# A change to a kernel

A Trainium2 kernel in Tile for eight cores. Each change is traced through the code before it is run; then its result is given, and at the end why.

## The inputs

From the reference program:

~~~python
D_MODEL = 1024
BATCH = 1
SEQ = 512
DEPTH = 1
D_BRANCH = 512
N_BRANCHES = 3
EPS = 1e-6
GMLP_CHUNK = 128
GMLP_GROUPS = 4
GMLP_GDIM = D_BRANCH // GMLP_GROUPS
GLA_HEADS = 4
GLA_DK = D_BRANCH // 2 // GLA_HEADS
GLA_DV = D_BRANCH // GLA_HEADS
GLA_GATE_RANK = 16
GLA_GATE_TAU = 16.0
GLA_CHUNK = 64
DSA_HEADS = 4
DSA_HDIM = D_BRANCH // DSA_HEADS
DSA_IDX_HEADS = 4
DSA_IDX_DIM = 64
DSA_QBLOCK = 128
DSA_TOPK_MAX = 256
N_BUCKETS = 32
MAX_DISTANCE = 128
N_GROUPS = 4
EXPERTS_PER_GROUP = 4
N_EXPERTS = N_GROUPS * EXPERTS_PER_GROUP
D_EXPERT = 256
TOPK_IN_GROUP = 2
IN_SIZES = (
    D_BRANCH, D_BRANCH,
    GLA_HEADS * GLA_DK, GLA_HEADS * GLA_DK,
    GLA_HEADS * GLA_DV, GLA_HEADS * GLA_DV,
    GLA_GATE_RANK,
    DSA_HEADS * DSA_HDIM, DSA_HEADS * DSA_HDIM, DSA_HEADS * DSA_HDIM,
    DSA_IDX_HEADS * DSA_IDX_DIM, DSA_IDX_DIM, DSA_IDX_HEADS,
    N_BRANCHES * D_MODEL,
)
N_IN = sum(IN_SIZES)
kernel_name = "hybrid_gmlp_gla_dsa_hier_moe"
~~~

## The kernel

This version passes the check below. Parts that the changes do not touch are left out, as marked.

~~~python
import math
import numpy as np
import ml_dtypes
import concourse.bass as bass
from concourse import mybir
AF = mybir.ActivationFunctionType
OP = mybir.AluOpType
AX = mybir.AxisListType
F32, F16, BF, I32 = mybir.dt.float32, mybir.dt.float16, mybir.dt.bfloat16, mybir.dt.int32
G8 = [list(range(8))]
EPS = 1e-6
NEG = -1e30
# ... lines 13 to 21 left out
def _consts():
    p = np.arange(128)
    ident = np.eye(128, dtype=np.float32)
    tri = (p[:, None] <= p[None, :]).astype(np.float32)
# ... lines 26 to 37 left out
def _bucket_onehot():
# ... lines 39 to 44 left out
    large = np.minimum(large, 31)
    b = np.where(n < 16, n, large)
    oh = np.zeros((33, 1024), np.float32)
# ... lines 48 to 50 left out
def _causal():
    r = np.arange(8)[:, None, None, None]
    hf = np.arange(2)[None, :, None, None]
    q = np.arange(64)[None, None, :, None]
    k = np.arange(256)[None, None, None, :]
    m = np.where(hf * 256 + k <= r * 64 + q, 0.0, NEG)
    return m.reshape(8, 128, 256).astype(ml_dtypes.bfloat16)
def kernel(tc, ins, outs):
    nc = tc.nc
    V, S, P = nc.vector, nc.scalar, nc.gpsimd
    class _Pinned:
        def __init__(self, eng):
            self._eng = eng
# ... lines 64 to 70 stand in the diff
    pid = nc.partition_id()
    c = pid // 2
    j = pid % 2
    con_d = nc.inline_tensor(_consts(), name="con_d")
    oh_d = nc.inline_tensor(_bucket_onehot(), name="oh_d")
    cm_d = nc.inline_tensor(_causal(), name="cm_d")
    sel_np = np.zeros((8, 16, 2, 128), np.float16)
# ... lines 78 to 81 left out
    lt_np = np.broadcast_to(np.tril(np.ones((4, 4), np.float32), -1), (64, 4, 4)).copy()
    lt_d = nc.inline_tensor(lt_np, name="lt_d")
    hf_np = np.zeros((128, 1), np.float32)
    hf_np[64:] = 1.0
    hf_d = nc.inline_tensor(hf_np, name="hf_d")
    w_in = ins["w_in"][0]
    w_mod = ins["w_mod"][0]
    wk = w_in.rearrange("(k p) n -> p k n", p=128)
    wmk = w_mod.rearrange("(p k) n -> p k n", p=128)
    with (
        tc.sbuf_pool(name="sb", bufs=1) as sb_,
        tc.sbuf_pool(name="wk2", bufs=2) as s2,
# ... lines 94 to 96 left out
        tc.tile_pool(name="dr", bufs=1, space=bass.MemoryType.DRAM) as dr,
    ):
        shared = {}
        for grp in (
            ("wqkv", "wouA", "evo0"),
            ("wgl", "wouB", "evo1"),
            ("widx", "wge"),
            ("wuv", "wue"),
            ("evkv", "wde"),
            ("wm2", "evh"),
            ("evyab", "yT0"),
            ("evyc", "yT1"),
            ("evhT", "evy0"),
            ("wga", "evy1"),
            ("wm1", "act"),
# ... lines 112 to 118 stand in the diff
            ("mtm", "h2g"),
        ):
            for nm in grp:
                shared[nm] = "sh_" + grp[0]
        class _SB:
            def tile(self, shape, dt, name):
                if name in shared:
                    return sb_.tile(shape, dt, name=name, tag=shared[name])
                return sb_.tile(shape, dt, name=name)
        sb = _SB()
        def mm(name, shape=(128, 512)):
            return pmm.tile(list(shape), F32, name=name, tag="mm")
        def tp(shape, dt, name):
            return ptp.tile(shape, dt, name=name, tag="tp")
        def sm(shape, name, dt=F32):
            return psm.tile(shape, dt, name=name, tag="sm")
        def bcast(dst, src, pattern, kind="repeat", stream=None):
            red = kind == "reduce"
            with tc.collective(replica_groups=G8, shared_outs=[dst], shared_ins=[src] if red else [], sems=1, stream=stream) as cc:
                (rv,) = cc.sems
                kw = dict(op=OP.add) if red else {}
                inc = cc.remote_dma_broadcast_einops(dst, src, remote_sem=rv, **{kind: pattern}, **kw)
                return cc.wait_inc(rv, inc, acquire=[dst], acquire_for_writing=[src] if red else [])
        def table_set(name):
            tc.keep_in_program_order(S.preload_act_table_set(name))
        def load(dst, src, parts=2, eng=D):
            n = dst.shape[1]
            step = n // parts
            for i in range(parts):
                eng.dma_start(out=dst[:, i * step:(i + 1) * step], in_=src[:, i * step:(i + 1) * step])
# ... lines 149 to 160 stand in the diff
        xb = sb.tile([128, 1024], BF, name="xb")
        D.dma_start(out=xb[:], in_=ins["x"][0])
        eps_t = sb.tile([128, 1], F32, name="eps_t")
        V.memset(eps_t[:], EPS)
        onesb = sb.tile([1, 128], BF, name="onesb")
        V.memset(onesb[:], 1.0)
        ones32 = sb.tile([128, 128], F32, name="ones32")
        P.memset(ones32[:], 1.0)
        idb = con[:, 0, :]
        tri = con[:, 1, :]
        adg = con[:, 4, :]
        ehl = con[:, 5:7, :]
        def rstd_act(ssq, n, name):
            r = sb.tile(list(ssq.shape), F32, name=name)
            Sp.activation(r[:], ssq, AF.Ln, bias=eps_t[0:ssq.shape[0], :], scale=1.0 / n)
            Sp.activation(r[:], r[:], AF.Exp, scale=-0.5)
            return r[:]
        cex = sb.tile([128, 8], F32, name="cex")
        Vp.tensor_scalar(cex[:], cb_[:], -80.0, None, OP.max)
        Sp.activation(cex[:], cex[:], AF.Exp, scale=-1.0)
        Vp.tensor_scalar(cex[:], cex[:], 1.0, None, OP.add)
        Vp.reciprocal(cex[:], cex[:])
        cact = sb.tile([128, 8], F32, name="cact")
        Vp.tensor_tensor(cact[:], cex[:], cb_[:], OP.mult)
        chl = sb.tile([128, 8, 2], F16, name="chl")
        Vp.tensor_copy(chl[:, :, 0], cact[:])
        Vp.tensor_tensor(chl[:, :, 1], cact[:], chl[:, :, 0], OP.subtract)
        sso_ = sb.tile([64, 1], F32, name="sso_")
        xsq = sb.tile([128, 1024], F32, name="xsq")
        Sp.activation(xsq[0:64, :], xo[:], AF.Square, accum_out=sso_[:])
        r0 = rstd_act(sso_[:], 1024, "r0")
# ... lines 192 to 205 stand in the diff
        held = D.dma_start(out=widx[:, :, 320:388], in_=wk[:, :, 4368:4436])
        tc.add_manual_dep(held.ins, mod1_ins.ins.name, mybir.DependencyInfo(mybir.DependencyClass.Sync, mybir.DependencyReason.DATA), reason="behind mod1")
        D.dma_start(out=widx[:, :, 256:320], in_=wk[:, :, 4368:4432])
        load(widx[:, :, 0:256], wk[:, :, 4112:4368], 2)
        cmask = sb.tile([128, 256], BF, name="cmask")
        D.dma_start(out=cmask[:], in_=cm_d[bass.ds(pid, 1), :, :].rearrange("a p k -> (a p) k"))
        rowb = sb.tile([13, 128], BF, name="rowb")
        D.dma_start(out=rowb[0:8, :], in_=ins["g_norm2"][0].rearrange("(k p) -> k p", p=128))
# ... lines 214 to 219 stand in the diff
        D.dma_start(out=wgl[:, :, 768:784], in_=wk[:, :, 2560:2576])
        w2g = sb.tile([17, 128], BF, name="w2g")
        D.dma_start(out=w2g[0:16, :], in_=ins["gla_w_gate2"][0][:, bass.ds(j * 128, 128)])
        D.dma_start(out=w2g[16:17, :], in_=ins["gla_b_gate"][:, bass.ds(j * 128, 128)])
        relb = sb.tile([33, 4], BF, name="relb")
        V.memset(relb[:], 1.0)
# ... lines 226 to 234 stand in the diff
        D.dma_start(out=hfc[:], in_=hf_d[:, :])
        idh = sb.tile([128, 128], F16, name="idh")
        P.tensor_copy(idh[:], idb)
        u16 = sb.tile([128, 128], F32, name="u16")
# ... lines 239 to 251 stand in the diff
        Vp.tensor_tensor(m1[:], ev1[:].rearrange("p a b -> p (a b)"), bmc[:, 0:16], OP.add)
        gs1 = sb.tile([128, 8], F32, name="gs1")
        Vp.scalar_tensor_tensor(gs1[:], m1[:, 8:16], 1.0, g1c, OP.add, OP.mult)
# ... lines 255 to 265 stand in the diff
        ikp = sm([128, 64], "ikp")
        for t, hx in enumerate((hoh, hol)):
            for k in range(8):
                T.matmul(ikp[:], lhsT=widx[:, k, 256:384], rhs=hx[:, k, :], start=t == 0 and k == 0, stop=t == 1 and k == 7)
        ikm = sb.tile([128, 2, 64], F16, name="ikm")
        Vp.tensor_copy(ikm[:, 0, :], ikp[:])
        Vp.tensor_tensor(ikm[:, 1, :], ikp[:], ikm[:, 0, :], OP.subtract)
        evik = sb.tile([128, 8, 2, 64], F16, name="evik")
        ik_mark = bcast(evik[:], ikm[:], "R p a f -> S p R a f", stream="ik")
        iqp = sm([128, 2, 64], "iqp")
        for h in range(2):
            for t, hx in enumerate((hoh, hol)):
                for k in range(8):
                    T.matmul(iqp[:, h, :], lhsT=widx[:, k, h * 128:(h + 1) * 128], rhs=hx[:, k, :], start=t == 0 and k == 0, stop=t == 1 and k == 7)
        iqh = sb.tile([128, 2, 64], F16, name="iqh")
        iql = sb.tile([128, 2, 64], F16, name="iql")
        Vp.tensor_copy(iqh[:], iqp[:])
        Vp.tensor_tensor(iql[:], iqp[:], iqh[:], OP.subtract)
        wps = sm([128, 4], "wps")
        for x in range(2):
            for t, hx in enumerate((hoh, hol)):
                for k in range(8):
# ... lines 288 to 296 stand in the diff
        xn = sb.tile([128, 8, 128], F32, name="xn")
        Vp.tensor_scalar(xn[:].rearrange("p k f -> p (k f)"), xb[:], r1, None, OP.mult)
        score = sb.tile([128, 256], F32, name="score")
        for h in range(4):
            rp = mm("rawp%d" % h, (128, 256))
# ... lines 302 to 309 left out
            rl = s2.tile([128, 256], F32, name="rl", tag="s1k")
            Sp.activation(rl[:], rp[:], AF.Relu)
            Vp.scalar_tensor_tensor(score[:], rl[:], iw[:, h:h + 1], cmask[:] if h == 0 else score[:], OP.mult, OP.add)
        xps = []
        for h in range(2):
            t = mm("xps%d" % h)[:].rearrange("p (a b) -> p a b", a=4)
            for k in range(4):
                T.transpose(t[:, k, :], xn[:, h * 4 + k, :], ident32)
            xps.append(t)
# ... lines 319 to 330 stand in the diff
            yi = sb.tile(shp, I32, name=name)
            V.tensor_scalar(yi[:], a[:].bitcast(I32), -0.5, float(0x5F3759DF), OP.mult, OP.add)
            y = yi[:].bitcast(F32)
# ... lines 334 to 343 stand in the diff
            for k in range(8):
                T.matmul(gqk[:, t * 128:(t + 1) * 128], lhsT=wgl[:, k, t * 128:(t + 1) * 128], rhs=hT[:, k, :], start=k == 0, stop=k == 7)
        gq = sb.tile([128, 128], F32, name="gq")
# ... lines 347 to 353 stand in the diff
        T.matmul(zps[:], lhsT=gaT[:], rhs=w2g[:], start=True, stop=True)
        gd = dr.tile([4, 1024], BF, name="gd")
        grow = sb.tile([4, 1024], BF, name="grow")
        for i in range(2):
# ... lines 358 to 364 stand in the diff
        load(wuv[:, :, 512:768], wk[:, :, bass.ds(j * 256, 256)], 2)
        wsr = sb.tile([128, 2, 128], BF, name="wsr")
        D.dma_start(out=wsr[:], in_=ins["gmlp_w_s"][0][bass.ds(j * 2, 2)].rearrange("g t s -> t g s"))
        bsr = sb.tile([1, 2, 128], BF, name="bsr")
        D.dma_start(out=bsr[:], in_=ins["gmlp_b_s"][:, bass.ds(j * 2, 2), :])
        lnr = sb.tile([128, 2, 256], BF, name="lnr")
        D.dma_start(out=lnr[:, 0, :], in_=ins["gmlp_ln_g"][0, bass.ds(j * 256, 256)].partition_broadcast(128))
# ... lines 372 to 377 stand in the diff
            src = bass.AP(gap.tensor, gap.offset + 448 + h * 1024 - pid * 64, [[1, 64], [1, 512]])
            D.dma_start(out=bias[64 * (h % 2):64 * (h % 2) + 64, h // 2, :], in_=src)
        wga = sb.tile([128, 3, 8, 128], BF, name="wga")
        for n in range(3):
            load(wga[:, n], wk[:, :, bass.ds(pid * 128 + 4436 + 1024 * n, 128)], 2)
        wbr = sb.tile([128, 3, 4, 128], BF, name="wbr")
        for n in range(3):
            D.dma_start(out=wbr[:, n], in_=ins["w_branch"][0][n].rearrange("(k p) d -> p k d", p=128)[:, :, bass.ds(pid * 128, 128)])
        wr = sb.tile([128, 8, 20], BF, name="wr")
        D.dma_start(out=wr[:, :, 0:4], in_=ins["w_group"][0].rearrange("(k p) n -> p k n", p=128))
        D.dma_start(out=wr[:, :, 4:20], in_=ins["w_router"][0].rearrange("(k p) n -> p k n", p=128))
        br = sb.tile([1, 20], BF, name="br")
        D.dma_start(out=br[:, 0:4], in_=ins["b_group"])
        D.dma_start(out=br[:, 4:20], in_=ins["b_router"])
        ltc = sb.tile([64, 4, 4], F32, name="ltc")
        D.dma_start(out=ltc[:], in_=lt_d[:, :, :])
        sel = sb.tile([16, 2, 128], F16, name="sel")
# ... lines 395 to 408 stand in the diff
        for i in range(4):
            S.activation(qsq[:], qkp[:, i * 128:(i + 1) * 128], AF.Square, accum_out=ss4[:, i:i + 1])
# ... lines 411 to 417 stand in the diff
        S.activation(zl[:], za[:], AF.Exp, scale=-1.0)
        S.activation(zl[:], zl[:], AF.Ln, bias=1.0)
        zr = sb.tile([128, 128], F32, name="zr")
        S.activation(zr[:], zps[:], AF.Relu, scale=-1.0)
        bps = sm([128, 128], "bps")
# ... lines 423 to 425 left out
        S.copy(B[:], bps[:])
        Bn = sb.tile([128, 2, 64], F32, name="Bn")
        S.activation(Bn[:].rearrange("p a b -> p (a b)"), B[:], AF.Copy, scale=-1.0)
        QQ = sb.tile([128, 2, 128], F32, name="QQ")
        KK = sb.tile([128, 2, 128], F32, name="KK")
# ... lines 431 to 437 stand in the diff
            S.activation(QQ[:, 0, cs], B[:, cs], AF.Exp, bias=Bn[:, x, 31:32])
        S.activation(Kh, B[:], AF.Exp, scale=-1.0, bias=B[:, 127:128])
        S.activation(Kx[:], B[:, 0:64], AF.Exp, scale=-1.0, bias=B[:, 63:64])
        S.activation(Qe, B[:], AF.Exp)
        S.activation(Qx[:], B[:, 64:128], AF.Exp, bias=Bn[:, 0, 63:64])
# ... lines 443 to 452 stand in the diff
        S.activation(kvm[:, 0:2, :], qtp[:, 0:2, :], AF.Copy, scale=qks[:])
# ... lines 454 to 466 stand in the diff
        S.copy(khs[:], khp[:])
        vps2 = mm("vps2")
        for k in range(8):
            T.matmul(vps2[:], lhsT=hT[:, k, :], rhs=wuv[:, k, 0:512], start=k == 0, stop=k == 7)
        stp = sm([128, 256], "stp")
        T.matmul(stp[:], lhsT=khs[:], rhs=gv[:], start=True, stop=True)
        S.copy(st[0:64, 0:128], stp[0:64, 0:128])
        S.copy(st[64:128, 0:128], stp[64:128, 128:256])
# ... lines 475 to 489 stand in the diff
                T.matmul(ups[:, g * 128:(g + 1) * 128], lhsT=wuv[:, k, 512 + g * 128:512 + (g + 1) * 128], rhs=hT[:, k, :], start=k == 0, stop=k == 7)
        wst = tp([128, 2, 128], BF, "wst")
# ... lines 492 to 498 stand in the diff
            load(w, ins["w_out"][0].rearrange("(k p) d -> p k d", p=128)[:, 4 * i:4 * i + 4, :], 4)
            wous.append(w)
        wge = sb.tile([128, 2, 8, 256], BF, name="wge")
        wue = sb.tile([128, 2, 8, 256], BF, name="wue")
        for e in range(2):
            load(wge[:, e], ins["w_exp_gate"][0, e].rearrange("(k p) f -> p k f", p=128), 2)
            load(wue[:, e], ins["w_exp_up"][0, e].rearrange("(k p) f -> p k f", p=128), 2)
        bgc = sb.tile([128, 3], F32, name="bgc")
        V.tensor_scalar(bgc[:], cols[:, 66:69], 0.5, None, OP.mult)
        gt = sb.tile([128, 3, 512], F16, name="gt")
        def gate(n):
            gp = mm("gatep%d" % n)
            for k in range(8):
                T.matmul(gp[:], lhsT=wga[:, n, k, :], rhs=evhT[:, :, k, :], start=k == 0, stop=k == 7)
            Sp.activation(gt[:, n, :], gp[:], AF.Tanh, scale=0.5, bias=bgc[:, n:n + 1])
        vg = sb.tile([128, 512], F32, name="vg")
# ... lines 515 to 572 stand in the diff
        qs = sb.tile([128, 4, 64], F16, name="qs")
        S.copy(qs[:], qs1[:].rearrange("p a b f -> p (a b) f")[:, :, bass.ds(j * 64, 64)])
        lps = []
        for hp in range(2):
            lp = mm("lp%d" % hp)
            T.matmul(lp[:], lhsT=adg, rhs=bias[:, hp, :], start=True, stop=False)
            for i in range(2):
                T.matmul(lp[64 * i:64 * i + 64, :], lhsT=qs[:, 2 * hp + i, :], rhs=evkv[:, hp:8:2, 2 + i, :], start=False, stop=False)
            lps.append(lp)
# ... lines 582 to 604 stand in the diff
            T.matmul(ops[:, h * 128:(h + 1) * 128], lhsT=AT[:, h, :], rhs=gv[:, h, :], start=False, stop=h == 1)
        sso = sb.tile([128, 2], F32, name="sso")
# ... lines 607 to 648 stand in the diff
        xrp = tp([128, 8, 64], BF, "xrp")
        for k in range(8):
            T.transpose(xrp[:, k, :], xo[:, k * 128:(k + 1) * 128], idb[0:64, 0:64])
        xr = sb.tile([128, 8, 64], F32, name="xr")
        S.copy(xr[:], xrp[:])
        m2p = sm([128, 4, 2], "m2p")
        for i in range(4):
            for k in range(8):
                T.matmul(m2p[:, i, :], lhsT=wm2[:, k, i * 128:(i + 1) * 128], rhs=chl[:, k, :], start=k == 0, stop=k == 7)
        md2 = sb.tile([128, 4], F32, name="md2")
        V.tensor_reduce(md2[:], m2p[:], AX.X, OP.add)
# ... lines 660 to 666 stand in the diff
            up = mm("up%d" % n)
            for k in range(4):
                T.matmul(up[:], lhsT=wbr[:, n, k, :], rhs=evyab[:, k // 2:8:2, 2 * n + k % 2, :], start=k == 0, stop=k == 3)
            V.scalar_tensor_tensor(mac[:] if n == 0 else mtm[:], gt[:, n, :], 1.0, up[:], OP.add, OP.mult)
        V.tensor_tensor(mac[:], mac[:], mtm[:], OP.add)
        S.mul(mac[:], mac[:], 0.5)
        m2 = sb.tile([128, 32], F32, name="m2")
        V.tensor_tensor(m2[:], ev2[:].rearrange("p a b -> p (a b)"), bmc[:, 16:48], OP.add)
        gt1, sh2, gt2 = m2[:, 0:8], m2[:, 8:16], m2[:, 24:32]
        gs2 = sb.tile([128, 8], F32, name="gs2")
        V.scalar_tensor_tensor(gs2[:], m2[:, 16:24], 1.0, g2c, OP.add, OP.mult)
        wr32 = sb.tile([128, 8, 20], F32, name="wr32")
        S.copy(wr32[:], wr[:])
        brp = sm([1, 20], "brp")
# ... lines 681 to 685 left out
        upc = mm("upc")
        for k in range(4):
            T.matmul(upc[:], lhsT=wbr[:, 2, k, :], rhs=evyc[:, :, k, :], start=k == 0, stop=k == 3)
        mrg = sb.tile([128, 512], F32, name="mrg")
        mT = sb.tile([128, 8, 64], F16, name="mT")
        V.scalar_tensor_tensor(mrg[:], gt[:, 2, :], 1.0, upc[:], OP.add, OP.mult)
# ... lines 692 to 697 stand in the diff
        x1g = sb.tile([128, 8, 64], F32, name="x1g")
        rbp = sm([128, 64], "rbp")
        for d in range(8):
            for k in range(8):
                T.matmul(otp[:, d, :], lhsT=wous[k // 4][:, k % 4, d * 128:(d + 1) * 128], rhs=mto[:, k, :], start=k == 0, stop=k == 7)
        for d in range(8):
            V.scalar_tensor_tensor(x1T[:, d, :], otp[:, d, :], gt1[:, d:d + 1], xr[:, d, :], OP.mult, OP.add)
            S.activation(sq2[:, d, :], x1T[:, d, :], AF.Square)
        for d in range(8):
            T.matmul(rbp[:], lhsT=ones32[:], rhs=sq2[:, d, :], start=d == 0, stop=d == 7)
        V.tensor_tensor(x1g[:], x1T[:], gs2[:].unsqueeze(2).to_broadcast([128, 8, 64]), OP.mult)
        rB = rstd_act(rbp[:], 1024, "rB")
        h2g = sb.tile([128, 8, 64], F32, name="h2g")
        V.tensor_tensor(h2g[:], x1g[:], rB.unsqueeze(1).to_broadcast([128, 8, 64]), OP.mult)
        h2T = sb.tile([128, 8, 64], F16, name="h2T")
        V.tensor_tensor(h2T[:], h2g[:], sh2.unsqueeze(2).to_broadcast([128, 8, 64]), OP.add)
        evh = sb.tile([128, 8, 8, 64], F16, name="evh")
        bcast(evh[:], h2T[:], "R p k t -> S p R k t", stream="h2")
        rtp = sm([64, 20], "rtp")
# ... lines 717 to 821 left out
~~~

## The check

Each version is built for the chip and then run in the instruction-level simulator with its race detector on. The run must end, and the outputs must be finite and agree with the reference within bounds. A version can fail by a data race, a semaphore race, a deadlock, NaN or inf, wrong values, a read of memory that it has not written, or a refusal by the build. The simulator fills memory that was never written with NaN and refuses most reads of bytes that still belong to an earlier tile. Tile gives a tile its slot at its first write; tiles of one tag take their slots in the order in which the code first writes them, while other ready work may be reordered; a deadlock over slots is found when the kernel is built.

## Change 1, to the kernel above

~~~diff
--- before.py
+++ after.py
@@ -64,7 +64,7 @@
         def __getattr__(self, op):
             call = getattr(self._eng, op)
             return lambda *a, **k: tc.keep_in_program_order(call(*a, **k))
-    T, Vp, Sp, D = _Pinned(nc.tensor), _Pinned(nc.vector), _Pinned(nc.scalar), _Pinned(nc.sync)
+    T, Vp, Sp, Pp, D = _Pinned(nc.tensor), _Pinned(nc.vector), _Pinned(nc.scalar), _Pinned(nc.gpsimd), _Pinned(nc.sync)
     outs = [o[:, :, :] for o in outs]
     ins = {k: v[tuple(slice(None) for _ in v.shape)] for k, v in ins.items()}
     out = outs[0]
@@ -112,7 +112,6 @@
             ("xsq", "evst"),
             ("xn", "gt"),
             ("xb", "stj"),
-            ("xno", "sall"),
             ("h32", "mrg"),
             ("vg", "sq2"),
             ("qkn", "x1g"),
@@ -149,12 +148,12 @@
         S.preload_act_table_set("natural_log_exp_and_others")
         cb_ = sb.tile([128, 8], BF, name="cb_")
         D.dma_start(out=cb_[:], in_=ins["c"][0].rearrange("(p k) -> p k", p=128))
+        xo = sb.tile([64, 1024], BF, name="xo")
+        Sp.dma_start(out=xo[:], in_=ins["x"][0, bass.ds(j * 64, 64), :])
         con = sb.tile([128, 7, 128], BF, name="con")
         Sp.dma_start(out=con[:], in_=con_d[:, :].rearrange("p (a b) -> p a b", a=7))
-        xo = sb.tile([64, 1024], BF, name="xo")
         wm1 = sb.tile([128, 8, 256], BF, name="wm1")
         load(wm1, wmk[:, :, bass.ds(pid * 256, 256)], 2)
-        Sp.dma_start(out=xo[:], in_=ins["x"][0, bass.ds(j * 64, 64), :])
         rows = sb.tile([56, 128], BF, name="rows")
         D.dma_start(out=rows[0:48, :], in_=ins["b_mod"][0].rearrange("(k p) -> k p", p=128))
         D.dma_start(out=rows[48:56, :], in_=ins["g_norm1"][0].rearrange("(k p) -> k p", p=128))
@@ -192,14 +191,27 @@
         id32 = sb.tile([128, 128], F32, name="id32")
         Vp.tensor_copy(id32[:], idb)
         ident32 = id32[:]
+        xop = tp([128, 8, 64], BF, "xop")
+        for k in range(8):
+            T.transpose(xop[:, k, :], xo[:, k * 128:(k + 1) * 128], idb[0:64, 0:64])
         mps = sm([128, 2, 2], "mps")
         for i in range(2):
             for k in range(8):
                 T.matmul(mps[:, i, :], lhsT=wm1[:, k, i * 128:(i + 1) * 128], rhs=chl[:, k, :], start=k == 0, stop=k == 7)
         mod1 = sb.tile([128, 2], F32, name="mod1")
         mod1_ins = Vp.tensor_reduce(mod1[:], mps[:], AX.X, OP.add)
-        xno = sb.tile([64, 8, 128], F32, name="xno")
-        Vp.tensor_scalar(xno[:].rearrange("p k f -> p (k f)"), xo[:], r0, None, OP.mult)
+        vps = tp([128, 72], BF, "vps")
+        T.transpose(vps[:, 0:56], rows[0:56, :], con[0:56, 0, 0:56])
+        cols = sb.tile([128, 69], F32, name="cols")
+        Vp.tensor_copy(cols[:, 0:56], vps[:, 0:56])
+        dg0 = sb.tile([64, 64], F32, name="dg0")
+        Vp.tensor_scalar(dg0[:], ident32[0:64, 0:64], r0, None, OP.mult)
+        r0p = sm([128, 64], "r0p")
+        T.matmul(r0p[:], lhsT=ones32[0:64, :], rhs=dg0[:], start=True, stop=True)
+        r0s = sb.tile([128, 64], F32, name="r0s")
+        Sp.copy(r0s[:], r0p[:])
+        xs = sb.tile([128, 8, 64], F32, name="xs")
+        Vp.tensor_tensor(xs[:], xop[:], r0s[:].unsqueeze(1).to_broadcast([128, 8, 64]), OP.mult)
         ev1 = sb.tile([128, 8, 2], F32, name="ev1")
         bcast(ev1[:], mod1[:], "R p f -> S p R f", stream="m1")
         widx = sb.tile([128, 8, 388], BF, name="widx")
@@ -214,6 +226,10 @@
         D.dma_start(out=rowb[8:9, :], in_=ins["dsa_qnorm_g"])
         D.dma_start(out=rowb[9:10, :], in_=ins["dsa_knorm_g"])
         D.dma_start(out=rowb[10:13, :], in_=ins["b_branch_gate"][0][:, bass.ds(pid * 128, 128)])
+        wqkv = sb.tile([128, 8, 3, 256], BF, name="wqkv")
+        for h in range(2):
+            for i, o in enumerate((2576, 3088, 3600)):
+                D.dma_start(out=wqkv[:, 4 * h:4 * h + 4, i, :], in_=wk[:, 4 * h:4 * h + 4, bass.ds(j * 256 + o, 256)])
         wgl = sb.tile([128, 8, 784], BF, name="wgl")
         load(wgl[:, :, 0:128], wk[:, :, bass.ds(j * 128 + 1024, 128)], 2)
         load(wgl[:, :, 128:256], wk[:, :, bass.ds(j * 128 + 1280, 128)], 2)
@@ -226,9 +242,6 @@
         D.dma_start(out=relb[0:32, :], in_=ins["rel_bias"])
         oh = sb.tile([33, 1024], BF, name="oh")
         D.dma_start(out=oh[:], in_=oh_d[:, :])
-        wqkv = sb.tile([128, 8, 3, 256], BF, name="wqkv")
-        for i, o in enumerate((2576, 3088, 3600)):
-            load(wqkv[:, :, i, :], wk[:, :, bass.ds(j * 256 + o, 256)], 2)
         load(wgl[:, :, 256:512], wk[:, :, bass.ds(j * 256 + 1536, 256)], 2)
         load(wgl[:, :, 512:768], wk[:, :, bass.ds(j * 256 + 2048, 256)], 2)
         hfc = sb.tile([128, 1], F32, name="hfc")
@@ -239,13 +252,6 @@
         P.tensor_copy(u16[:], con[:, 2, :])
         swp = sb.tile([128, 128], F32, name="swp")
         P.tensor_copy(swp[:], con[:, 3, :])
-        xpo = tp([128, 8, 64], F32, "xpo")
-        for k in range(8):
-            T.transpose(xpo[:, k, :], xno[:, k, :], ident32[0:64, 0:64])
-        vps = tp([128, 72], BF, "vps")
-        T.transpose(vps[:, 0:56], rows[0:56, :], con[0:56, 0, 0:56])
-        cols = sb.tile([128, 69], F32, name="cols")
-        Vp.tensor_copy(cols[:, 0:56], vps[:, 0:56])
         bmc = cols[:, 0:48]
         g1c = cols[:, 48:56]
         m1 = sb.tile([128, 16], F32, name="m1")
@@ -255,11 +261,9 @@
         h32 = sb.tile([128, 8, 64], F32, name="h32")
         hoh = sb.tile([128, 8, 64], F16, name="hoh")
         hol = sb.tile([128, 8, 64], F16, name="hol")
-        for q in range(2):
-            ks = slice(4 * q, 4 * q + 4)
-            Vp.tensor_tensor(h32[:, ks], xpo[:, ks], gs1[:, ks].unsqueeze(2).to_broadcast([128, 4, 64]), OP.mult)
-            Vp.tensor_tensor(h32[:, ks], h32[:, ks], m1[:, ks].unsqueeze(2).to_broadcast([128, 4, 64]), OP.add)
-            Sp.copy(hoh[:, ks], h32[:, ks])
+        for k in range(8):
+            Vp.tensor_scalar(h32[:, k, :], xs[:, k, :], gs1[:, k:k + 1], m1[:, k:k + 1], OP.mult, OP.add)
+            Sp.activation(hoh[:, k, :], xs[:, k, :], AF.Identity, bias=m1[:, k:k + 1], scale=gs1[:, k:k + 1])
         for q in range(2):
             ks = slice(4 * q, 4 * q + 4)
             Vp.tensor_tensor(hol[:, ks], h32[:, ks], hoh[:, ks], OP.subtract)
@@ -288,9 +292,6 @@
                     T.matmul(wps[64 * x:64 * x + 64, :], lhsT=hx[:, k, :], rhs=widx[:, k, 384:388], start=t == 0 and k == 0, stop=t == 1 and k == 7)
         iw = sb.tile([128, 4], F32, name="iw")
         Vp.tensor_copy(iw[:], wps[:])
-        evhT = sb.tile([128, 8, 8, 64], F16, name="evhT")
-        with tc.issue_after(ik_mark.ins):
-            bcast(evhT[:], hoh[:], "R p k t -> S p R k t", stream="ht")
         ss1 = sb.tile([128, 1], F32, name="ss1")
         Sp.activation(xsq[:], xb[:], AF.Square, accum_out=ss1[:])
         r1 = rstd_act(ss1[:], 1024, "r1")
@@ -319,12 +320,27 @@
         hT = sb.tile([128, 8, 128], F16, name="hT")
         for k in range(8):
             src = xps[k // 4][:, k % 4, :]
-            Sp.activation(hT[:, k, :], src, AF.Identity, bias=m1[:, k:k + 1], scale=gs1[:, k:k + 1])
+            if k % 2 == 0:
+                Sp.activation(hT[:, k, :], src, AF.Identity, bias=m1[:, k:k + 1], scale=gs1[:, k:k + 1])
+            else:
+                Vp.tensor_scalar(hT[:, k, :], src, gs1[:, k:k + 1], m1[:, k:k + 1], OP.mult, OP.add)
+        LO = sb.tile([128, 258], F32, name="LO")
+        Lp, Op = LO[:, 0:129], LO[:, 129:258]
+        P.memset(LO[:, 0:1], 3e38)
+        P.memset(LO[:, 129:130], 3e38)
+        work = sb.tile([128, 256], F32, name="work")
+        cur = score
+        for i in range(16):
+            m8 = Lp[:, 1 + 8 * i:9 + 8 * i]
+            Vp.max(m8, cur[:])
+            if i < 15:
+                Vp.match_replace(work[:], m8, cur[:], -3e38)
+            cur = work
         vps2_ = tp([128, 16], BF, "vps2_")
         T.transpose(vps2_[:, 0:13], rowb[:], con[0:13, 0, 0:13])
         S.copy(cols[:, 56:69], vps2_[:, 0:13])
         g2c = cols[:, 56:64]
-        def rstd_of(ssq, n, name, eps=EPS):
+        def rstd_of(ssq, n, name, eps=EPS, V=V):
             shp = list(ssq.shape)
             a = sb.tile(shp, F32, name=name + "_a")
             V.tensor_scalar(a[:], ssq, 1.0 / n, eps, OP.mult, OP.add)
@@ -334,10 +350,22 @@
             t = sb.tile(shp, F32, name=name + "_t")
             for _ in range(2):
                 V.tensor_tensor(t[:], y, y, OP.mult)
-                V.scalar_tensor_tensor(t[:], t[:], -0.5, a[:], OP.mult, OP.mult)
-                V.scalar_tensor_tensor(y, t[:], 1.5, y, OP.add, OP.mult)
+                V.tensor_tensor(t[:], t[:], a[:], OP.mult)
+                V.tensor_scalar(t[:], t[:], -0.5, 1.5, OP.mult, OP.add)
+                V.tensor_tensor(y, t[:], y, OP.mult)
             return y
         gqk = mm("gqk")
+        qkp = mm("qkp")
+        vvp = mm("vvp")
+        for k in range(8):
+            f, l = k == 0, k == 7
+            T.matmul(qkp[:], lhsT=hT[:, k, :], rhs=wqkv[:, k, 0:2, :], start=f, stop=l)
+            vl = T.matmul(vvp[:, 0:256], lhsT=hT[:, k, :], rhs=wqkv[:, k, 2, :], start=f, stop=l)
+        evhT = sb.tile([128, 8, 8, 64], F16, name="evhT")
+        with tc.issue_after(vl.ins):
+            bcast(evhT[:], hoh[:], "R p k t -> S p R k t", stream="ht")
+        qks = sb.tile([128, 1], F32, name="qks")
+        V.scalar_tensor_tensor(qks[:], cols[:, 64:65], 128.0 ** -0.5, cols[:, 65:66], OP.mult, OP.mult)
         for k in range(8):
             T.matmul(gqk[0:16, 256:384], lhsT=wgl[:, k, 768:784], rhs=hT[:, k, :], start=k == 0, stop=k == 7)
         for t in range(2):
@@ -347,7 +375,7 @@
         gk = sb.tile([128, 128], F32, name="gk")
         gaT = sb.tile([17, 128], F16, name="gaT")
         P.memset(gaT[:], 1.0)
-        Sp.copy(gaT[0:16, :], gqk[0:16, 256:384])
+        S.copy(gaT[0:16, :], gqk[0:16, 256:384])
         S.activation(gq[:], gqk[:, 0:128], AF.Copy, scale=0.125)
         S.copy(gk[:], gqk[:, 128:256])
         zps = sm([128, 128], "zps")
@@ -358,7 +386,6 @@
             gp = mm("gp%d" % i)
             T.matmul(gp[0:4, :], lhsT=relb[:], rhs=oh[:, i * 512:(i + 1) * 512], start=True, stop=True)
             S.copy(grow[:, i * 512:(i + 1) * 512], gp[0:4, :])
-        D.dma_start(out=gd[:], in_=grow[:])
         wuv = sb.tile([128, 8, 768], BF, name="wuv")
         load(wuv[:, :, 0:256], wk[:, :, bass.ds(j * 256 + 512, 256)], 2)
         load(wuv[:, :, 256:512], wk[:, :, bass.ds(j * (-256) + 768, 256)], 2)
@@ -372,6 +399,7 @@
         D.dma_start(out=lnr[:, 1, :], in_=ins["gmlp_ln_b"][0, bass.ds(j * 256, 256)].partition_broadcast(128))
         gng = sb.tile([128, 128], BF, name="gng")
         D.dma_start(out=gng[:], in_=ins["gla_norm_g"][0].partition_broadcast(128))
+        D.dma_start(out=gd[:], in_=grow[:])
         bias = sb.tile([128, 2, 512], BF, name="bias")
         gap = gd[:]
         for h in range(4):
@@ -395,14 +423,9 @@
         D.dma_start(out=sel[:], in_=sel_d[bass.ds(pid, 1), :, :, :].rearrange("a e i m -> (a e) i m"))
         wm2 = sb.tile([128, 8, 512], BF, name="wm2")
         load(wm2, wmk[:, :, bass.ds(pid * 512 + 2048, 512)], 4)
-        qks = sb.tile([128, 1], F32, name="qks")
-        V.scalar_tensor_tensor(qks[:], cols[:, 64:65], 128.0 ** -0.5, cols[:, 65:66], OP.mult, OP.mult)
-        qkp = mm("qkp")
-        for k in range(8):
-            T.matmul(qkp[:], lhsT=hT[:, k, :], rhs=wqkv[:, k, 0:2, :], start=k == 0, stop=k == 7)
-        vvp = mm("vvp")
-        for k in range(8):
-            T.matmul(vvp[:, 0:256], lhsT=hT[:, k, :], rhs=wqkv[:, k, 2, :], start=k == 0, stop=k == 7)
+        gvr = mm("gvr")
+        for k in range(8):
+            T.matmul(gvr[:], lhsT=hT[:, k, :], rhs=wgl[:, k, 256:768], start=k == 0, stop=k == 7)
         kvm = sb.tile([128, 6, 128], F16, name="kvm")
         ss4 = sb.tile([128, 4], F32, name="ss4")
         qsq = sb.tile([128, 128], F32, name="qsq")
@@ -411,7 +434,8 @@
         r4 = rstd_act(ss4[:], 128, "r4")
         S.copy(kvm[:, 4:6, :].rearrange("p a b -> p (a b)"), vvp[:, 0:256])
         qkn = sb.tile([128, 4, 128], F32, name="qkn")
-        V.tensor_tensor(qkn[:], qkp[:].rearrange("p (a b) -> p a b", a=4), r4.unsqueeze(2).to_broadcast([128, 4, 128]), OP.mult)
+        for i in range(4):
+            S.activation(qkn[:, i, :], qkp[:, i * 128:(i + 1) * 128], AF.Copy, scale=r4[:, i:i + 1])
         za = sb.tile([128, 128], F32, name="za")
         zl = sb.tile([128, 128], F32, name="zl")
         S.activation(za[:], zps[:], AF.Abs)
@@ -431,7 +455,7 @@
         Qm, Qe, Km, Kh = QQ[:, 0, :], QQ[:, 1, :], KK[:, 0, :], KK[:, 1, :]
         Qx = sb.tile([128, 64], F32, name="Qx")
         Kx = sb.tile([128, 64], F32, name="Kx")
-        CAP = float(np.exp(60.0))
+        CAP = float(np.exp(40.0))
         for x in range(2):
             cs = slice(64 * x, 64 * x + 64)
             S.activation(KK[:, 0, cs], B[:, cs], AF.Exp, scale=-1.0, bias=B[:, 64 * x + 31:64 * x + 32])
@@ -443,10 +467,6 @@
         st = sb.tile([128, 132], F32, name="st")
         P.memset(st[:, 128:132], 0.0)
         S.copy(st[:, 128:129], QQ[:, 1, 127:128])
-        V.scalar_tensor_tensor(KK[:], KK[:], CAP, gk[:].unsqueeze(1).to_broadcast([128, 2, 128]), OP.min, OP.mult)
-        V.tensor_tensor(Kx[:], Kx[:], gk[:, 0:64], OP.mult)
-        V.scalar_tensor_tensor(QQ[:], QQ[:], CAP, gq[:].unsqueeze(1).to_broadcast([128, 2, 128]), OP.min, OP.mult)
-        V.tensor_tensor(Qx[:], Qx[:], gq[:, 64:128], OP.mult)
         qtp = tp([128, 4, 128], F32, "qtp")
         for i in range(4):
             T.transpose(qtp[:, i, :], qkn[:, i, :], ident32)
@@ -454,13 +474,37 @@
         S.copy(kvm[:, 2:4, :], qtp[:, 2:4, :])
         evkv = sb.tile([128, 8, 6, 128], F16, name="evkv")
         bcast(evkv[:], kvm[:], "R p a f -> S p R a f", stream="kv")
-        gvr = mm("gvr")
-        for k in range(8):
-            T.matmul(gvr[:], lhsT=hT[:, k, :], rhs=wgl[:, k, 256:768], start=k == 0, stop=k == 7)
+        P.tensor_scalar(KK[:, 0, :], KK[:, 0, :], CAP, None, OP.min)
+        P.tensor_tensor(KK[:], KK[:], gk[:].unsqueeze(1).to_broadcast([128, 2, 128]), OP.mult)
+        P.tensor_tensor(Kx[:], Kx[:], gk[:, 0:64], OP.mult)
+        P.tensor_scalar(QQ[:, 0, :], QQ[:, 0, :], CAP, None, OP.min)
+        P.tensor_tensor(QQ[:], QQ[:], gq[:].unsqueeze(1).to_broadcast([128, 2, 128]), OP.mult)
+        P.tensor_tensor(Qx[:], Qx[:], gq[:, 64:128], OP.mult)
         gv = sb.tile([128, 2, 128], F16, name="gv")
         S.copy(gv[:].rearrange("p a b -> p (a b)"), gvr[:, 0:256])
         gr = sb.tile([128, 256], F32, name="gr")
         S.copy(gr[:], gvr[:, 256:512])
+        opp = sm([128, 128], "opp")
+        T.matmul(opp[:], lhsT=swp[:], rhs=Lp[:, 1:129], start=True, stop=True)
+        Vp.tensor_copy(Op[:, 1:129], opp[:])
+        mn = sb.tile([128, 129], F32, name="mn")
+        thr = sb.tile([128, 1], F32, name="thr")
+        Vp.tensor_tensor(mn[:], Lp, Op[:, 128::-1], OP.min)
+        Vp.tensor_reduce(thr[:], mn[:], AX.X, OP.max)
+        cg = sb.tile([128, 2], F32, name="cg")
+        quo = sb.tile([128, 1], F32, name="quo")
+        eq = sb.tile([128, 256], F32, name="eq")
+        cum = sb.tile([128, 256], F32, name="cum")
+        cnt = sb.tile([128, 258], F32, name="cnt")
+        Vp.tensor_scalar(eq[:], score[:], thr[:], None, OP.is_equal)
+        Vp.tensor_scalar(cnt[:], LO[:], thr[:], None, OP.is_gt, OP.add, accum_out=cg[:, 0:1])
+        Vp.tensor_tensor_scan(cum[:], eq[:], eq[:], 0.0, OP.add, OP.max)
+        Vp.tensor_scalar(mn[:, 0:128], Op[:, 1:129], thr[:], None, OP.is_equal, OP.add, accum_out=cg[:, 1:2])
+        Vp.scalar_tensor_tensor(quo[:], cg[:, 1:2], hfc[:], cg[:, 0:1], OP.mult, OP.add)
+        Vp.tensor_scalar(quo[:], quo[:], -1.0, 130.0, OP.mult, OP.add)
+        Vp.scalar_tensor_tensor(cum[:], cum[:], quo[:], eq[:], OP.is_gt, OP.mult)
+        nsel = sb.tile([128, 256], BF, name="nsel")
+        Vp.scalar_tensor_tensor(nsel[:], score[:], thr[:], cum[:], OP.is_lt, OP.add)
         khp = sm([128, 128], "khp")
         T.transpose(khp[:], Kh, ident32)
         khs = sb.tile([128, 128], F16, name="khs")
@@ -475,15 +519,17 @@
         evst = sb.tile([128, 8, 132], F32, name="evst")
         bcast(evst[:], st[:], "R p f -> S p R f", stream="st")
         AT = sb.tile([128, 2, 128], F16, name="AT")
-        P.memset(AT[:], 0.0)
+        AT32 = sb.tile([128, 2, 128], F32, name="AT32")
+        P.memset(AT32[:], 0.0)
         for h in range(2):
             o = 64 * h
             ap_ = sm([128, 128], "ap%d" % h)
             T.matmul(ap_[0:64, 0:64], lhsT=KK[o:o + 64, 0, 0:64], rhs=QQ[o:o + 64, 0, 0:64], start=True, stop=True)
             T.matmul(ap_[0:64, 64:128], lhsT=Kx[o:o + 64, :], rhs=Qx[o:o + 64, :], start=True, stop=True)
             T.matmul(ap_[64:128, 64:128], lhsT=KK[o:o + 64, 0, 64:128], rhs=QQ[o:o + 64, 0, 64:128], start=True, stop=True)
-            V.tensor_tensor(AT[0:64, h, :], ap_[0:64, :], tri[0:64, :], OP.mult)
-            V.tensor_tensor(AT[64:128, h, 64:128], ap_[64:128, 64:128], tri[64:128, 64:128], OP.mult)
+            S.copy(AT32[0:64, h, :], ap_[0:64, :])
+            S.copy(AT32[64:128, h, 64:128], ap_[64:128, 64:128])
+            P.tensor_tensor(AT[:, h, :], AT32[:, h, :], tri, OP.mult)
         ups = mm("ups", (128, 256))
         for g in range(2):
             for k in range(8):
@@ -492,7 +538,8 @@
         for g in range(2):
             T.transpose(wst[:, g, :], wsr[:, g, :], idb)
         wsT = sb.tile([128, 2, 128], BF, name="wsT")
-        V.tensor_tensor(wsT[:], wst[:], tri.unsqueeze(1).to_broadcast([128, 2, 128]), OP.mult)
+        S.copy(wsT[:], wst[:])
+        P.tensor_tensor(wsT[:], wsT[:], tri.unsqueeze(1).to_broadcast([128, 2, 128]), OP.mult)
         wous = []
         for i in range(2):
             w = sb.tile([128, 4, 1024], BF, name="wou" + "AB"[i])
@@ -515,58 +562,23 @@
         Sp.activation(vg[:], vps2[:], AF.Gelu_apprx_tanh)
         ug = sb.tile([128, 256], F32, name="ug")
         Sp.activation(ug[:], ups[:], AF.Gelu_apprx_tanh)
-        bst = sb.tile([128, 6], F32, name="bst")
-        V.bn_stats(bst[:], vg[:])
-        mv = sb.tile([128, 2], F32, name="mv")
-        V.bn_aggr(mv[:], bst[:])
-        rv_ = rstd_of(mv[:, 1:2], 1.0, "rv_")
-        V.tensor_scalar(vg[:, 0:256], vg[:, 0:256], mv[:, 0:1], rv_, OP.subtract, OP.mult)
-        vn = sb.tile([128, 256], F16, name="vn")
-        V.tensor_tensor(vg[:, 0:256], vg[:, 0:256], lnr[:, 0, :], OP.mult)
-        V.tensor_tensor(vn[:], vg[:, 0:256], lnr[:, 1, :], OP.add)
         gth = sb.tile([128, 256], F32, name="gth")
-        Sp.activation(gth[:], gr[:], AF.Tanh, scale=0.5)
-        V.tensor_tensor(gr[:].rearrange("p (a b) -> p a b", a=2), gr[:].rearrange("p (a b) -> p a b", a=2),
+        S.activation(gth[:], gr[:], AF.Tanh, scale=0.5)
+        P.tensor_tensor(gr[:].rearrange("p (a b) -> p a b", a=2), gr[:].rearrange("p (a b) -> p a b", a=2),
                         gng[:].unsqueeze(1).to_broadcast([128, 2, 128]), OP.mult)
         sg = sb.tile([128, 2, 128], F32, name="sg")
-        V.scalar_tensor_tensor(sg[:].rearrange("p a b -> p (a b)"), gth[:], 1.0, gr[:], OP.add, OP.mult)
+        P.tensor_scalar(gth[:], gth[:], 1.0, None, OP.add)
+        P.tensor_tensor(sg[:].rearrange("p a b -> p (a b)"), gth[:], gr[:], OP.mult)
+        bst = sb.tile([128, 6], F32, name="bst")
+        Vp.bn_stats(bst[:], vg[:])
+        mv = sb.tile([128, 2], F32, name="mv")
+        Vp.bn_aggr(mv[:], bst[:])
+        rv_ = rstd_of(mv[:, 1:2], 1.0, "rv_", V=P)
+        P.tensor_scalar(vg[:, 0:256], vg[:, 0:256], mv[:, 0:1], rv_, OP.subtract, OP.mult)
+        vn = sb.tile([128, 256], F16, name="vn")
+        P.tensor_tensor(vg[:, 0:256], vg[:, 0:256], lnr[:, 0, :], OP.mult)
+        P.tensor_tensor(vn[:], vg[:, 0:256], lnr[:, 1, :], OP.add)
         gate(0)
-        Lp = sb.tile([128, 129], F32, name="Lp")
-        Op = sb.tile([128, 129], F32, name="Op")
-        P.memset(Lp[:, 0:1], 3e38)
-        P.memset(Op[:, 0:1], 3e38)
-        work = sb.tile([128, 256], F32, name="work")
-        cur = score
-        for i in range(16):
-            m8 = Lp[:, 1 + 8 * i:9 + 8 * i]
-            V.max(m8, cur[:])
-            if i < 15:
-                V.match_replace(work[:], m8, cur[:], -3e38)
-            cur = work
-        opp = sm([128, 128], "opp")
-        T.matmul(opp[:], lhsT=swp[:], rhs=Lp[:, 1:129], start=True, stop=True)
-        Vp.tensor_copy(Op[:, 1:129], opp[:])
-        mn = sb.tile([128, 129], F32, name="mn")
-        thr = sb.tile([128, 1], F32, name="thr")
-        Vp.tensor_tensor(mn[:], Lp[:], Op[:, 128::-1], OP.min)
-        Vp.tensor_reduce(thr[:], mn[:], AX.X, OP.max)
-        cg = sb.tile([128, 3], F32, name="cg")
-        Vp.tensor_scalar(mn[:, 0:128], Lp[:, 1:129], thr[:], None, OP.is_gt, OP.add, accum_out=cg[:, 0:1])
-        Vp.tensor_scalar(mn[:, 0:128], Op[:, 1:129], thr[:], None, OP.is_gt, OP.add, accum_out=cg[:, 1:2])
-        Vp.tensor_scalar(mn[:, 0:128], Op[:, 1:129], thr[:], None, OP.is_equal, OP.add, accum_out=cg[:, 2:3])
-        quo = sb.tile([128, 1], F32, name="quo")
-        Vp.tensor_tensor(cg[:, 2:3], cg[:, 2:3], hfc[:], OP.mult)
-        Vp.tensor_reduce(quo[:], cg[:], AX.X, OP.add)
-        Vp.tensor_scalar(quo[:], quo[:], -1.0, 128.0, OP.mult, OP.add)
-        eq = sb.tile([128, 256], F32, name="eq")
-        cum = sb.tile([128, 256], F32, name="cum")
-        Vp.tensor_scalar(eq[:], score[:], thr[:], None, OP.is_equal)
-        Vp.tensor_tensor_scan(cum[:], eq[:], eq[:], 0.0, OP.add, OP.max)
-        Vp.scalar_tensor_tensor(cum[:], cum[:], quo[:], eq[:], OP.is_gt, OP.mult)
-        nsel = sb.tile([128, 256], BF, name="nsel")
-        Vp.scalar_tensor_tensor(nsel[:], score[:], thr[:], cum[:], OP.is_lt, OP.add)
-        gate(1)
-        table_set("natural_log_exp_and_others")
         qs1 = sb.tile([128, 2, 2, 128], F16, name="qs1")
         S.copy(qs1[:].rearrange("p a b f -> p a (b f)").unsqueeze(1),
                       evkv[:].rearrange("p (a b) t f -> p a b (t f)", b=2)[:, bass.ds(c, 1), :, 0:256])
@@ -582,23 +594,49 @@
         for hp in range(2):
             for x in range(2):
                 T.matmul(lps[hp][:, 256 * x:256 * x + 256], lhsT=ehl[:, x, :], rhs=nsel[:], start=False, stop=x == 1)
+        stj = sb.tile([128, 4, 132], F32, name="stj")
+        S.copy(stj[:].unsqueeze(2), evst[:].rearrange("p (a b) f -> p a b f", b=2)[:, :, bass.ds(j, 1), :])
+        sall = sb.tile([128, 4, 128], F32, name="sall")
+        P.memset(sall[:, 0, :], 0.0)
+        P.tensor_copy(sall[:, 1, :], stj[:, 0, 0:128])
+        for i in (1, 2):
+            P.tensor_scalar(sall[:, i + 1, :], sall[:, i, :], stj[:, i, 128:129], None, OP.mult)
+            P.tensor_tensor(sall[:, i + 1, :], sall[:, i + 1, :], stj[:, i, 0:128], OP.add)
+        s0 = sb.tile([128, 2, 128], F32, name="s0")
+        P.memset(s0[:], 0.0)
+        S.copy(s0[0:64, 0:1, :], sall[0:64, bass.ds(c, 1), :])
+        S.copy(s0[64:128, 1:2, :], sall[64:128, bass.ds(c, 1), :])
+        ycm = sb.tile([128, 4, 64], F16, name="ycm")
+        ycp = sm([128, 4, 64], "ycp")
+        mx = sb.tile([128, 2], F32, name="mx")
+        sme = sb.tile([128, 2], F32, name="sme")
+        pe = sb.tile([128, 2, 4, 128], F16, name="pe")
+        for hp in range(2):
+            Vp.tensor_reduce(mx[:, hp:hp + 1], lps[hp][:], AX.X, OP.max)
+            Vp.tensor_scalar(mx[:, hp:hp + 1], mx[:, hp:hp + 1], -1.0, None, OP.mult)
+            Sp.activation(pe[:, hp].rearrange("p a b -> p (a b)"), lps[hp][:], AF.Exp, bias=mx[:, hp:hp + 1], accum_out=sme[:, hp:hp + 1])
         yab = sb.tile([128, 4, 128], F16, name="yab")
         mxp = mm("mxp", (128, 256))
         for g in range(2):
             T.matmul(mxp[:, g * 128:(g + 1) * 128], lhsT=vn[:, g * 128:(g + 1) * 128], rhs=wsT[:, g, :], start=True, stop=False)
             T.matmul(mxp[:, g * 128:(g + 1) * 128], lhsT=onesb[:], rhs=bsr[:, g, :], start=False, stop=True)
-        V.tensor_tensor(yab[:, 0:2, :].rearrange("p a b -> p (a b)"), ug[:], mxp[:], OP.mult)
-        stj = sb.tile([128, 4, 132], F32, name="stj")
-        S.copy(stj[:].unsqueeze(2), evst[:].rearrange("p (a b) f -> p a b f", b=2)[:, :, bass.ds(j, 1), :])
-        sall = sb.tile([128, 4, 128], F32, name="sall")
-        V.memset(sall[:, 0, :], 0.0)
-        V.tensor_copy(sall[:, 1, :], stj[:, 0, 0:128])
-        for i in (1, 2):
-            V.scalar_tensor_tensor(sall[:, i + 1, :], sall[:, i, :], stj[:, i, 128:129], stj[:, i, 0:128], OP.mult, OP.add)
-        s0 = sb.tile([128, 2, 128], F32, name="s0")
-        V.memset(s0[:], 0.0)
-        S.copy(s0[0:64, 0:1, :], sall[0:64, bass.ds(c, 1), :])
-        S.copy(s0[64:128, 1:2, :], sall[64:128, bass.ds(c, 1), :])
+        Vp.tensor_tensor(yab[:, 0:2, :].rearrange("p a b -> p (a b)"), ug[:], mxp[:], OP.mult)
+        for hp in range(2):
+            Vp.reciprocal(sme[:, hp:hp + 1], sme[:, hp:hp + 1])
+            dgn = s2.tile([128, 128], F16, name="dgn")
+            Vp.tensor_scalar(dgn[:], idh[:], sme[:, hp:hp + 1], None, OP.mult)
+            ptt = tp([128, 4, 128], F32, "ptt%d" % hp)
+            for i in range(4):
+                T.matmul(ptt[:, i, :], lhsT=pe[:, hp, i, :], rhs=dgn[:], start=True, stop=True)
+            pT = s2.tile([128, 4, 128], F16, name="pT")
+            Vp.tensor_copy(pT[:, 0:2], ptt[:, 0:2])
+            Sp.copy(pT[:, 2:4], ptt[:, 2:4])
+            for i in range(2):
+                for k in range(4):
+                    T.matmul(ycp[:, 2 * hp + i, :], lhsT=evkv[:, 2 * k + hp, 4 + i, :], rhs=pT[:, k, 64 * i:64 * i + 64], start=k == 0, stop=k == 3)
+            Vp.tensor_copy(ycm[:, 2 * hp:2 * hp + 2, :], ycp[:, 2 * hp:2 * hp + 2, :])
+        evyc = sb.tile([128, 8, 4, 64], F16, name="evyc")
+        bcast(evyc[:], ycm[:], "R p a f -> S p R a f", stream="yc")
         ops = mm("ops")
         T.matmul(ops[:, 0:256], lhsT=Qe, rhs=s0[:], start=True, stop=False)
         for h in range(2):
@@ -607,42 +645,21 @@
         osq = sb.tile([128, 128], F32, name="osq")
         for h in range(2):
             S.activation(osq[:], ops[:, h * 128:(h + 1) * 128], AF.Square, accum_out=sso[:, h:h + 1])
-        ro = rstd_of(sso[:], 128, "ro")
+        ro = rstd_of(sso[:], 128, "ro", V=P)
         yb = sb.tile([128, 2, 128], F32, name="yb")
         for h in range(2):
-            V.scalar_tensor_tensor(yb[:, h, :], ops[:, h * 128:(h + 1) * 128], ro[:, h:h + 1], sg[:, h, :], OP.mult, OP.mult)
+            S.activation(yb[:, h, :], ops[:, h * 128:(h + 1) * 128], AF.Copy, scale=ro[:, h:h + 1])
+        P.tensor_tensor(yb[:], yb[:], sg[:], OP.mult)
+        gate(1)
         gp2 = mm("gatep2")
         for k in range(8):
             T.matmul(gp2[:], lhsT=wga[:, 2, k, :], rhs=evhT[:, :, k, :], start=k == 0, stop=k == 7)
-        ycm = sb.tile([128, 4, 64], F16, name="ycm")
-        ycp = sm([128, 4, 64], "ycp")
-        for hp in range(2):
-            mx = s2.tile([128, 1], F32, name="mx")
-            V.tensor_reduce(mx[:], lps[hp][:], AX.X, OP.max)
-            V.tensor_scalar(mx[:], mx[:], -1.0, None, OP.mult)
-            sme = s2.tile([128, 1], F32, name="sme")
-            pe = s2.tile([128, 512], F32, name="pe", tag="s2k")
-            S.activation(pe[:], lps[hp][:], AF.Exp, bias=mx[:], accum_out=sme[:])
-            V.reciprocal(sme[:], sme[:])
-            pn = s2.tile([128, 4, 128], F16, name="pn")
-            V.tensor_scalar(pn[:].rearrange("p a b -> p (a b)"), pe[:], sme[:], None, OP.mult)
-            ptt = tp([128, 4, 128], F16, "ptt%d" % hp)
-            for i in range(4):
-                T.transpose(ptt[:, i, :], pn[:, i, :], idh[:])
-            pT = s2.tile([128, 4, 128], F16, name="pT")
-            S.copy(pT[:], ptt[:])
-            for i in range(2):
-                for k in range(4):
-                    T.matmul(ycp[:, 2 * hp + i, :], lhsT=evkv[:, 2 * k + hp, 4 + i, :], rhs=pT[:, k, 64 * i:64 * i + 64], start=k == 0, stop=k == 3)
-            V.tensor_copy(ycm[:, 2 * hp:2 * hp + 2, :], ycp[:, 2 * hp:2 * hp + 2, :])
         ybp = tp([128, 2, 128], F32, "ybp")
         for h in range(2):
             T.transpose(ybp[:, h, :], yb[:, h, :], ident32)
         S.activation(yab[:, 2:4, :], ybp[:], AF.Copy, scale=0.5)
         evyab = sb.tile([128, 8, 4, 128], F16, name="evyab")
         bcast(evyab[:], yab[:], "R p a f -> S p R a f", stream="yab")
-        evyc = sb.tile([128, 8, 4, 64], F16, name="evyc")
-        bcast(evyc[:], ycm[:], "R p a f -> S p R a f", stream="yc")
         wde = sb.tile([128, 2, 2, 1024], BF, name="wde")
         for e in range(2):
             load(wde[:, e], ins["w_exp_down"][0, e].rearrange("(k p) d -> p k d", p=128), 2)
@@ -660,7 +677,6 @@
         ev2 = sb.tile([128, 8, 4], F32, name="ev2")
         bcast(ev2[:], md2[:], "R p f -> S p R f", stream="m2")
         Sp.activation(gt[:, 2, :], gp2[:], AF.Tanh, scale=0.5, bias=bgc[:, 2:3])
-        table_set("natural_log_exp_and_others")
         mac = sb.tile([128, 512], F32, name="mac")
         mtm = sb.tile([128, 512], F32, name="mtm")
         for n in range(2):
@@ -692,6 +708,7 @@
         V.scalar_tensor_tensor(mT[:].rearrange("p a b -> p (a b)"), mrg[:], 0.5, mac[:], OP.mult, OP.add)
         mto = sb.tile([128, 8, 64], F16, name="mto")
         bcast(mto[:], mT[:], "R p S t -> S p R t", kind="rearrange", stream="mg")
+        table_set("natural_log_exp_and_others")
         otp = mm("otp")[:].rearrange("p (a b) -> p a b", a=8)
         x1T = sb.tile([128, 8, 64], F32, name="x1T")
         sq2 = sb.tile([128, 8, 64], F32, name="sq2")
~~~

### Trace

1. Hunks, in order.
- `Pp` is added and used nowhere shown.
- The tag pair `("xno","sall")` goes.
- `xo` loads ahead of `con` on the scalar queue.
- `xno`/`xpo` give way to `xop` (tp), `dg0`, `r0p` (sm), `r0s`, `xs`; `vps`/`cols` move up.
- `wqkv` loads ahead of `wgl`.
- `h32`/`hoh` go per k.
- The `evhT` broadcast moves behind `vl`.
- Half of `hT` goes to `Vp`; the top-k moves up, into `LO`.
- `rstd_of` takes an engine.
- `qkp`, `vvp`, `gvr` move up; the `gd` store moves down.
- GLA elementwise work, `vn`, `sall` go to `P`; `CAP` becomes exp(40).
- Softmax uses `pe` F16, `dgn` and matmuls into F32 `ptt`.
- The `evyc` broadcast precedes `evyab`; table preloads change.

2. New input path, tag tp. `T` is pinned: eight `xop` transposes, `mps`, then `vps`, then `r0p`. `xop` is read only by `xs`, which needs `r0s`, which needs `r0p`, behind `vps` on `T`. Would `vps` wait for `xop`'s slot? With one tp slot that is a cycle. The old order had the same need: `xpo` was read with `gs1`, whose `g1c` came from `cols`, copied from `vps`, written after `xpo`. Code that built therefore has at least two tp slots, and `xop` plus `vps` fit. The `Vp` order, `mod1`, `cols`, `dg0`, `xs`, meets its producers forwards.

3. Values of that path. `ones32[0:64,:]` as lhsT by `dg0` [64,64] gives [128,64], each column t equal to r0[t]. `xop[:, k, :]` is the transpose of `xo[:, k*128:...]`, 128 by 64, BF to BF. `xs` has one PSUM input. For k=0, k=4 and k=7, `h32[:, k]` is xs·gs1+m1 with column k; `hoh` is the same in F16, and `hol` subtracts that actual `hoh`. `rows`, `r0`, `ones32` all have writers above.

4. Slots of mm. First writes are now `qkp`, `vvp`, then `gqk` (its tile call is earlier, its first matmul later), `gp0`, `gp1`, `gvr`, `vps2`, `ups`, `gatep0`, `lp0`, `lp1`, `mxp`, `ops`, `gatep1`, `gatep2`. The bufs line is left out. The old order held `lp0` and `lp1` together until the `nsel` matmuls on `T`, so at least two slots exist; take three. With three: `qkp`, `vvp`, `gqk`; `gqk` frees through the unpinned `S.copy(gaT...)`, `gq`, `gk`; `qkp` frees through `qsq`, `r4`, `qkn`; none waits for later `T` work. Later, `gatep0` frees by its tanh, `lp0` and `lp1` by the `pe` exponentials, and `mxp` by `yab`. `mxp` takes the third slot, and its `vn` comes from the vector and Pool engines, which wait on nothing later on `T`. No cycle with three.

5. sm and tp further on. sm: `zps`, `bps`, `opp`, `khp`, `stp`, `ap0`, `ap1`, `ycp`. `opp` on `T` waits for sixteen `Vp.max` rounds, which need only `score`. `ycp` is drained before `m2p`. tp: `qtp`, `wst`, `ptt0`, `ptt1`, `ybp`; `ptt` F32 is 4·128·4 = 2048 bytes, one bank.

6. Top-k count. Does including the sentinels in `LO[:]` shift the quota? Columns 0 and 129 hold 3e38 and both exceed `thr`, adding 2; the constant went from 128 to 130, cancelling them. `quo` = 130 − (cg0 + cg1·hfc) equals the old value. Round 0 writes LO 1..8, round 7 57..64, round 15 121..128; `Op[:,1:129]` covers 130..257; the two memsets cover 0 and 129. All 258 columns are written before `cnt`. `Op[:, 128::-1]` runs 257 down to 129, inside the tile. `mn` becomes scratch only after `thr` is reduced.

7. Pool operands. The Trainium skill's PSUM page says that GpSimd cannot touch PSUM. New Pool inputs: `KK`, `QQ`, `Kx`, `Qx`, `gk`, `gq`, `AT32`, `tri`, `wsT`, `gr`, `gng`, `gth`, `vg`, `mv`, `lnr`, `stj`, `sall`, `sso`, `yb`, `sg`: all SBUF tiles. PSUM goes first through `S.copy(AT32...)`, `S.copy(wsT[:], wst[:])` and the scaled Copy into `yb`. The GPSIMD page warns that program order does not order the Q7 cores across partitions; these operations stay partition-aligned and Tile tracks them.

8. `rstd_of`. t = y², times a, then −0.5t+1.5, times y: the same Newton step, twice. `V=V` binds at definition. Closed.

9. GLA numbers. The min now covers only `KK[:,0]` and `QQ[:,0]`. The other halves are exp(B) and exp(B127−B), at most 1 for a decaying B. Could the F32 copy in `AT32` be inf and then NaN under the 0 mask? Each factor is at most e^40, a product about 5.5e34, and 64 terms 3.5e36, times modest gq·gk: finite. `st` copies `QQ[:,1,127:128]` above the Pool multiply, so that order is tracked. `AT32` is zeroed, then its live blocks written, so `AT` is whole.

10. Softmax. `ptt[:, i]` = pe^T·diag(1/sum), [keys, queries], as the old transpose of `pn`. `pe` is at most 1 in F16, 1/sum at least 1/512, and `sme` accumulates in F32. The `Vp` and `Sp` copies out of one `ptt` bank are two engines on a bank; Tile serialises same-bank pairs.

11. DMA order and shared tags. `wouA` waits on `wqkv`'s matmuls and `wouB` on `gvr`, both on `T` from loads issued earlier. `wue` waits on `ups`, which needs nothing later on `D`. `gd` is stored before `bias` reads it. `wde` waits for `evkv`'s last reader, the `ycp` matmuls, whose inputs are loaded already.

12. `issue_after(vl.ins)`. `vl` is a PE instruction, and the block may trace nothing there; then the broadcast is merely not delayed. `hoh` is not rewritten and `evhT` is first in its tag, so either order is safe. `evyc` before `evyab` uses separate streams and slots.

13. Table sets. The dropped preloads leave exp after tanh; the ScalarE page says that a compiler pass loads a set wherever an activation needs one. Only speed is at stake.

14. Space. `sall` plus `xs` (4096 bytes) replace `xno`'s 4096; `pe`, `AT32`, `cnt`, `dgn`, `dg0`, `r0s` add about 5 KiB, and `pn` frees 2 KiB, the old `pe` perhaps 4. The total cannot be formed from the printed lines.

15. Weighing: no certain fault stands. The riskiest new access is `xop` held across `vps`, closed by the two tp slots that the old `xpo`/`gs1` chain already required. Space and the PE-anchored edge remain as small doubts. The forecast is a pass.

Verdict before the run: it passes the check (chance of passing: 80 in 100).

### Result

The version passed the check.

## Why change 1 passed

A near version produced NaN or inf:

~~~text
concourse.bass_interp.WorkerFailure: Worker process crashed during simulation: 1 (exit code 1), 3 (exit code 1), 5 (exit code 1), 6 (exit code 1), 7 (exit code 1), 8 (exit code 1)
Worker 1 raised bass_rust.NonfiniteError: AT_713 has 92 nonfinite elements, 0.5615234375%
(The other workers' errors are in this exception's `raised`, and on stderr.)
~~~

From that version to this one:

~~~diff
--- before.py
+++ after.py
@@ -520,5 +520,6 @@
         bcast(evst[:], st[:], "R p f -> S p R f", stream="st")
         AT = sb.tile([128, 2, 128], F16, name="AT")
-        P.memset(AT[:], 0.0)
+        AT32 = sb.tile([128, 2, 128], F32, name="AT32")
+        P.memset(AT32[:], 0.0)
         for h in range(2):
             o = 64 * h
@@ -527,7 +528,7 @@
             T.matmul(ap_[0:64, 64:128], lhsT=Kx[o:o + 64, :], rhs=Qx[o:o + 64, :], start=True, stop=True)
             T.matmul(ap_[64:128, 64:128], lhsT=KK[o:o + 64, 0, 64:128], rhs=QQ[o:o + 64, 0, 64:128], start=True, stop=True)
-            S.copy(AT[0:64, h, :], ap_[0:64, :])
-            S.copy(AT[64:128, h, 64:128], ap_[64:128, 64:128])
-            P.tensor_tensor(AT[:, h, :], AT[:, h, :], tri, OP.mult)
+            S.copy(AT32[0:64, h, :], ap_[0:64, :])
+            S.copy(AT32[64:128, h, 64:128], ap_[64:128, 64:128])
+            P.tensor_tensor(AT[:, h, :], AT32[:, h, :], tri, OP.mult)
         ups = mm("ups", (128, 256))
         for g in range(2):
~~~

The place most easily broken is the unmasked score copy. The entries of `ap_` that `tri` sets to 0, with the key's row behind the query's column, pair one token's capped `QQ[:, 0]` factor with a later token's capped `KK[:, 0]` factor. With `CAP = float(np.exp(40.0))` each factor is at most about 2.35e17, so a product reaches about 5.5e34 and a sum of 64 about 3.5e36, times gq·gk: inside float32, whose limit is about 3.4e38, unless gq·gk nears 100.

F16 ends at 65504. The near version ran `S.copy(AT[0:64, h, :], ap_[0:64, :])` into an F16 `AT` and masked afterwards with `tri`. Large entries became inf on that copy, and inf times the mask's 0 would be NaN. The message fits: `AT_713 has 92 nonfinite elements, 0.5615234375%`; 92 is that share of 16384, and one head's half `AT[:, h, :]` is 128·128 = 16384. That is the size of the Pool multiply's operand, while the two copies write 8192 and 4096 elements; the message names no instruction.

The passing version keeps the unmasked values in `AT32`, F32, and `P.tensor_tensor(AT[:, h, :], AT32[:, h, :], tri, OP.mult)` narrows to F16 only after the mask has set them to 0. The rule, from the code and the message: mask before narrowing when the discarded entries can exceed the narrow range. The kernel before the change multiplied PSUM by `tri` straight into `AT`.

On a chip. No chip run of this version is shown, and a pass in the simulator leaves that open.

The trace in hindsight. The forecast was right. Step 9 decided it: it asked whether `AT32` could be inf before the 0 mask, and its 5.5e34 and 3.5e36 recount correctly. It said "F32 copy" but did not say that F16 would fail.

Step 7's list of new Pool inputs is incomplete: it omits `rv_` and the tiles inside `rstd_of`. Those come from the SBUF pool too, so its finding stands.

Step 14 is right in "add about 5 KiB": `pe` 2048, `AT32` 1024, `cnt` 1032, `dgn` 512, `dg0` 256, `r0s` 256 make 5128 bytes, so the figure holds.

Steps 4, 5 and 14 rest partly on the left-out pool lines; the passing build settles slots and space. Step 12's guess that the edge may be empty affects timing only. Step 13 speaks of dropped preloads, but the diff drops one `table_set` and moves the other behind the `mto` broadcast; its finding does not depend on that.

To carry over. When a masked PSUM product is split into an evacuating copy and a later mask multiply, check that the copy's dtype holds the unmasked values, since inf times 0 is NaN.
